# A change to a kernel

A Trainium2 kernel in raw Bass. Each change is traced through the code before it is run; then its result is given, and at the end why.

## The inputs

From the reference program:

~~~python
D_MODEL = 1024
BATCH = 1
SEQ = 512
DEPTH = 1
DEC_BATCH = 8
DEC_SEQ = 1
PAST_LEN = 2048
PAGE_SIZE = 128
N_HEADS = 8
HEAD_DIM = 128
N_KV_HEADS = 2
Q_GROUP = N_HEADS // N_KV_HEADS
ATTN_WIDTH = N_HEADS * HEAD_DIM
IDX_HEADS = 16
IDX_DIM = 64
TOPK_MAX = 256
Q_BLOCK = 128
D_INNER = 2 * D_MODEL
SSM_HEAD_DIM = 64
SSM_HEADS = D_INNER // SSM_HEAD_DIM
SSM_GROUPS = 8
HEADS_PER_GROUP = SSM_HEADS // SSM_GROUPS
D_STATE = 128
CONV_W = 4
CONV_DIM = D_INNER + 2 * SSM_GROUPS * D_STATE
CHUNK = 128
D_FF = -(-(-(-8 * D_MODEL // 3)) // 256) * 256
EPS = 1e-6
SPLIT_SIZES = (ATTN_WIDTH, N_KV_HEADS * HEAD_DIM, N_KV_HEADS * HEAD_DIM,
               IDX_HEADS * IDX_DIM, IDX_DIM, IDX_HEADS,
               D_INNER, CONV_DIM, SSM_HEADS, D_MODEL, D_MODEL)
D_IN_PROJ = (ATTN_WIDTH + 2 * N_KV_HEADS * HEAD_DIM + IDX_HEADS * IDX_DIM + IDX_DIM + IDX_HEADS
             + D_INNER + CONV_DIM + SSM_HEADS + 2 * D_MODEL)
F32 = jnp.float32
~~~

The reference program's inputs, by name, type and shape:

~~~text
x_prompt: float32 [1, 512, 1024]
x_sample: float32 [8, 1, 1024]
cache_k: float32 [1, 160, 128, 2, 128]
cache_v: float32 [1, 160, 128, 2, 128]
cache_idx_k: float32 [1, 160, 128, 64]
state_ssm: float32 [1, 8, 32, 64, 128]
state_conv: float32 [1, 8, 3, 4096]
page_table: int32 [8, 16]
norm1_w: float32 [1, 1024]
w_in: float32 [1, 1024, 10864]
idx_ln_w: float32 [1, 64]
idx_ln_b: float32 [1, 64]
conv_w: float32 [1, 4, 4096]
conv_b: float32 [1, 4096]
dt_bias: float32 [1, 32]
a_log: float32 [1, 32]
d_skip: float32 [1, 32]
ssm_norm_w: float32 [1, 2048]
w_attn_br: float32 [1, 1024, 1024]
w_ssm_br: float32 [1, 2048, 1024]
w_out: float32 [1, 1024, 1024]
norm2_w: float32 [1, 1024]
w_ffn_gate: float32 [1, 1024, 2816]
w_ffn_up: float32 [1, 1024, 2816]
w_ffn_down: float32 [1, 2816, 1024]
normf_w: float32 [1024]
~~~

## The kernel

This version passes the check below. Parts that the changes do not touch are left out, as marked.

~~~python
from contextlib import ExitStack
import concourse.bass as bass
from concourse import mybir
from concourse.alu_op_type import AluOpType as ALU
ACT = mybir.ActivationFunctionType
AX = mybir.AxisListType
# ... lines 7 to 12 stand in the diff
NB = 8
T = SEQ + NB
TH = T // 2
KT = D // P
# ... lines 17 to 19 left out
PAST = 2048
PAGE = 128
NPG = PAST // PAGE
NG = 8
NS = 128
# ... lines 25 to 27 left out
TOPK = 256
TOPK_P = 128
EPS = 1e-6
LOW = -3.0e38
MASK = -1.0e30
OPEN = 1
# ... lines 34 to 41 left out
NK = 1043
# ... lines 43 to 50 left out
def build(nc, x_prompt, x_sample, cache_k, cache_v, cache_idx_k, state_ssm, state_conv, page_table,
# ... lines 52 to 56 left out
    with ExitStack() as ctx:
        def sb(name, shape, dt=F32):
            return ctx.enter_context(nc.sbuf_tensor(name, shape, dt))
        sems = {}
        def S(name):
            if name not in sems:
                sems[name] = ctx.enter_context(nc.semaphore(name))
            return sems[name]
# ... lines 65 to 67 left out
        work = sb("work", [P, 16384])
        ssm_o = sb("ssm_o", [P, 16, T])
        ring = sb("ring", [P, NSLOT, KT, 2 * P])
        cst = sb("cst", [P, NK])
# ... lines 72 to 79 left out
        ps = ctx.enter_context(nc.psum_tensor("ps", [P, 8, 512], F32))
        ident, ones = cst[:, K_ID:K_ID + P], cst[:, K_ONE:K_ONE + P]
        blk64, tri, cbias = cst[:, K_BLK:K_BLK + P], cst[:, K_TRI:K_TRI + P], cst[:, K_CB:K_CB + P]
# ... lines 83 to 105 left out
        smp, k1 = W(keep, PAST + 1)
        sel_idx, k1 = W(k1, TOPK)
        small, k1 = W(k1, T)
        dtT = small[0:32, :]
        acT, k1 = W(k1, T)
# ... lines 111 to 132 left out
        drelu, at = W(at, 16)
# ... lines 134 to 137 left out
        dsc, at = W(at, NB * 2 * 8)
# ... lines 139 to 164 left out
        PB = [(4, 0), (4, 128), (4, 256), (5, 0), (5, 128), (5, 256), (6, 0), (6, 128), (6, 256), (6, 384)]
        amx = sb("amx", [P, 4])
        anm = sb("anm", [P, 4])
        asum = sb("asum", [P, 4])
        rt = sb("rt", [P, 5])
# ... lines 170 to 176 stand in the diff
        def R(off, *shape):
# ... lines 178 to 188 left out
        st, sa = W(sa, 2, NB, NS)
        Y, sa = W(sa, 2, T)
        th, sa = W(sa, 2, T)
        thz, sa = W(sa, 2, T)
        sqg, sa = W(sa, 2, T)
# ... lines 194 to 210 left out
        def G(*shape):
            nonlocal so
            n = 1
            for d in shape:
                n *= d
            v = smallg[:, so:so + n]
            so += n
            if len(shape) == 2:
                v = v.rearrange("p (a b) -> p a b", b=shape[1])
            if len(shape) == 3:
                v = v.rearrange("p (a b c) -> p a b c", b=shape[1], c=shape[2])
            return v
        cw = G(24)
        dtg, atg = G(4, 4), G(4, 4)
        sct = G(4, 24)
# ... lines 226 to 233 stand in the diff
        KV, da = W(da, 2, 16, 256)
# ... lines 235 to 240 left out
        pos, da = W(da, 16)
# ... lines 242 to 272 left out
        sq2s[0] = sq2s[1] = [sq2[:, 0, :], sq2[:, 1, :]]
# ... lines 274 to 279 stand in the diff
        GM_SLOTS = [0, 1, 2, 5]
# ... lines 281 to 295 left out
        SUMS_MIX, SUMS_XN, SUMS_HID = 0, 16, 32
# ... lines 297 to 303 stand in the diff
        POS_READ, LROW_READY, DEXP_DONE, PTD_READY = 1, 2, 3, 4
# ... lines 305 to 345 left out
        def load(sp, slot, src, freed=None, col=0):
# ... lines 347 to 386 left out
        def root_norm(act, e, n):
            act.wait_ge(S("norm_summed"), e + 1)
            for rows, cols in ((P, slice(0, 4)), (NB, slice(4, 5))):
                act.activation(rt[0:rows, cols], ps[0:rows, 6, cols], ACT.Sqrt, scale=1.0 / n,
                               bias=eps[0:rows, 0:1]).then_inc(S("norm_root"), 1)
# ... lines 392 to 414 left out
        def rms_dve(v, i, e, w_col):
            recip_norm(v, e)
            v.wait_ge(S("norm_copied"), 2 * e + 2)
            for k in range(KT):
                v.scalar_tensor_tensor(xn[:, k, :], xT[:, k, :], vec[:, w_col + k:w_col + k + 1], rbcs[i],
# ... lines 420 to 426 stand in the diff
            sp.sem_inc(S("sout_out"), OPEN)
            sp.dma_start(cst[:, 0:2 * P], consts[:, 0:2 * P]).then_inc(S("ident_in"), 16)
# ... lines 429 to 435 stand in the diff
                r += n
            sp.dma_start(tapload, conv_w[0].rearrange("i (n p) -> (i n) p", p=P)).then_inc(S("vecs_in"), 16)
            with nc.allow_non_contiguous_dma(reason="a few small vectors"):
                for i, v in enumerate((dt_bias, a_log)):
                    sp.dma_start(hvec[0:32, i:i + 1], v[0].rearrange("(p o) -> p o", o=1)).then_inc(S("vecs_in"), 16)
                for i, v in enumerate((idx_ln_w, idx_ln_b)):
                    for h in range(2):
                        sp.dma_start(ilv[64 * h:64 * h + 64, i:i + 1],
                                     v[0].rearrange("(p o) -> p o", o=1)).then_inc(S("vecs_in"), 16)
                sp.dma_start(dskload[0:2, 0:16], d_skip[0].rearrange("(j k) -> k j", k=2)).then_inc(S("vecs_in"), 16)
# ... lines 446 to 455 left out
                load(sp, 3 + s, w_block(w_in, (3 + s) * 256), N_QKV + 2 * s + 2)
# ... lines 457 to 467 stand in the diff
            sp.wait_ge(S("kvtok_copied"), 5)
# ... lines 469 to 493 left out
            def store_state(g):
                sp.wait_ge(S("state_new"), 2 * g + 2)
                for j in range(2):
                    sp.dma_start(ssm_sample[0].rearrange("b (j h) p n -> (h p) j b n", h=2)[
                        :, bass.ds(2 * g + j, 1)].rearrange("p o b n -> p (o b) n"), st[:, j]).then_inc(S("state_out"), 16)
            def store_conv(g):
                sp.wait_ge(S("ctok_ready"), g + 1)
                for o, c, n in ((0, 256 * g, 256), (256, DI + P * g, P), (384, DI + NG * P + P * g, P)):
                    sp.dma_start(conv_prompt[0, 0][:, bass.ds(c, n)], ctok[0:3, o:o + n]).then_inc(S("ctok_out"), 16)
                    sp.dma_start(conv_sample[0, :, 2, :][:, bass.ds(c, n)], ctok[3:11, o:o + n]).then_inc(S("ctok_out"), 16)
            def store_prompt_state(g):
                sp.wait_ge(S("sout_ready"), g + 1)
                sp.dma_start(ssm_prompt[0, 0].rearrange("h p n -> (h p) n").rearrange("(j q) n -> q j n", q=P)[
                    :, bass.ds(2 * g, 2)], sout).then_inc(S("sout_out"), 16)
            for _ in group_weights(0):
# ... lines 509 to 516 stand in the diff
            load_conv(0)
# ... lines 518 to 520 left out
            def group_io(g, more, last=False):
# ... lines 522 to 529 left out
                if not last:
                    sp.wait_ge(S("state_out"), 32 * g + 32)
# ... lines 532 to 544 left out
            def load_sbr(it, freed):
                load(sp, SBR_SLOTS[it][0], w_block(w_ssm_br, it * 256), freed[0])
                load(sp, SBR_SLOTS[it][1], w_block(w_ssm_br, it * 256, k0=D), freed[1])
# ... lines 548 to 553 stand in the diff
            sp.wait_ge(S("h_done"), 4 * NG)
# ... lines 555 to 560 stand in the diff
            for it in range(4):
# ... lines 562 to 578 left out
            for p in range(1, 4):
                for i, slot in enumerate(DOWN_SLOTS[p % 2]):
                    load_after(sp, Q_DOWN - 1 if p == 1 else Q_DOWN + p - 2, slot,
                               w_block(w_ffn_down, 256 * p, k0=D * i, kt=(8, 8, 6)[i]))
            for b in range(4):
                sp.wait_ge(S("y_ready"), 2 * b + 2)
# ... lines 585 to 591 stand in the diff
            sp.wait_ge(S("sout_out"), 16 * NG + OPEN)
        @block.tensor
        def _(pe):
# ... lines 595 to 609 left out
            def decode_scores(pe):
# ... lines 611 to 646 left out
            pe.sem_inc(S("idx_done"), TILE)
            for name in ("dec_done", "p_turned", "o_done", "logits_done"):
                pe.sem_inc(S(name), OPEN)
            pe.wait_ge(S("ident_in"), 16)
            for b in range(4):
# ... lines 652 to 654 left out
                for k in range(KT):
                    mm = pe.transpose(ps[:, 2 * (b % 2) + k // 4, (k % 4) * P:(k % 4 + 1) * P],
                                      xtok[:, b, k * P:(k + 1) * P], ident)
                mm.then_inc(S("x_turned"), 1)
            pe.wait_ge(S("xs_in"), 16)
            for k in range(KT):
                mm = pe.transpose(ps[:, 5, k * NB:(k + 1) * NB], xstok[0:NB, k * P:(k + 1) * P], ident[0:NB, 0:NB])
# ... lines 662 to 669 stand in the diff
                      stop=True).then_inc(S("tensor_mark"), 1)
# ... lines 671 to 680 left out
            pe.transpose(ps[0:NPG, 6, 0:NB], pgf[0:NB, 0:NPG], ident[0:NB, 0:NB]).then_inc(S("tensor_mark"), 1)
# ... lines 682 to 717 left out
            for b in range(5):
                n, bank = (P, 5 + b % 2) if b < 4 else (NB, 5)
# ... lines 720 to 724 left out
            def group_tile(g, i, k0=0, k1=KT):
                s, j = i // 2, i % 2
                if k0:
                    pass
                elif i == 2:
                    pe.wait_ge(S("bc_in"), 32 * g + 32)
                elif j == 0:
                    pe.wait_ge(w_in_slot[s], 16 * (g + F_SSM[s]) + 16)
                dense(pe, 6 * g + N_SSM + i, j, block_of(s, j), xns, k0=k0, k1=k1)
# ... lines 734 to 741 left out
            def values(i, kv):
                for b in range(4):
                    pe.wait_ge(S("p_ready"), 4 * i + b + 1)
                    for c in range(b + 1):
                        n = AT[b] // P + c
                        bank, col = PB[n]
# ... lines 748 to 777 left out
            def step_aux(g, prev):
# ... lines 779 to 782 left out
                for i in range(4):
                    mm = pe.transpose(ps[0:11, 5, i * P:(i + 1) * P], raw[:, i, SEQ:SEQ + 11], ident)
                mm.then_inc(S("ctok_done"), 1)
                for i in range(4):
                    mm = pe.transpose(ps[:, 4, i * 24:(i + 1) * 24], scl[:, i * P:(i + 1) * P], ident[0:24, 0:24])
                if prev:
# ... lines 789 to 794 stand in the diff
            def step_turn(g, prev):
                pe.wait_ge(S("ctok_ready"), g + 1)
                pe.wait_ge(S("silu_done"), 4 * g + 3)
                for c in range(4):
                    pe.transpose(ps[:, 5, c * P:(c + 1) * P], xc[:, 2, c * P:(c + 1) * P], ident)
# ... lines 800 to 823 left out
            def step_y(g, c):
# ... lines 825 to 835 left out
                                  start=False, stop=True)
# ... lines 837 to 847 stand in the diff
                if prev:
                    spread_norm(pe, g)
                step_turn(g, prev)
                D(2)
                step_decode(g)
# ... lines 853 to 860 stand in the diff
                    D(5, 5, 8)
                step_y(g, 2)
                step_y(g, 3)
                if not more:
# ... lines 865 to 871 stand in the diff
                group(g, True, True)
            group(NG - 1, True, False)
# ... lines 874 to 879 stand in the diff
            def sbr(it, j):
# ... lines 881 to 883 left out
                dense(pe, SBR_TILES[it] + j, j, block_of(slots[0], j) + block_of(slots[1], j),
# ... lines 885 to 895 stand in the diff
            pe.wait_ge(S("norm_copied"), 2 * NG + 2)
            pe.wait_ge(S("decode_read"), POS_READ)
            pe.wait_ge(S("vector_mark"), QK_NEW_READY)
            pe.matmul(ps[0:64, 7, TOPK:TOPK + 1], qk_new.rearrange("p b h -> p (b h)"), ones[:, 0:1],
# ... lines 900 to 985 left out
            def head(q, sums=None):
# ... lines 987 to 1045 left out
        def _(act):
# ... lines 1047 to 1130 left out
            for b in range(5):
                n, bank = (P, 5 + b % 2) if b < 4 else (NB, 5)
                act.wait_ge(S("kv_turned"), b + 1)
                act.activation(kvtok[0:n, b, :], ps[0:n, bank, :], ACT.Copy).then_inc(S("kvtok_copied"), 1)
            with act.Fori(0, NH // 2) as k:
                for i in (2 * k, 2 * k + 1):
                    for b in range(4):
                        act.wait_ge(S("neg_max"), 4 * i + b + 1)
                        l = lg[:, AT[b]:AT[b] + EXT[b]]
                        act.activation(l, l, ACT.Exp, scale=SCALE, bias=anm[:, b:b + 1],
                                       accum_out=asum[:, b:b + 1]).then_inc(S("exp_done"), 1)
# ... lines 1142 to 1150 left out
            def tile_in(g, i):
# ... lines 1152 to 1158 left out
                else:
                    j = i - 4
                    z = ssm_o[:, bass.ds(2 * g + j, 1), :].rearrange("p o (h t) -> p (o h) t", h=2)
                    act.activation(two(thz[:, j, :]), tile_out(j), ACT.Tanh, scale=0.5).then_inc(S("thz_ready"), 1)
                    act.activation(z, tile_out(j), ACT.Copy, scale=0.5).then_inc(S("dense_read"), 1)
            def gate_ahead(i):
                if i < 2:
                    act.wait_ge(S("ctok_done"), NG)
# ... lines 1167 to 1176 stand in the diff
                    act.wait_ge(S("y_done"), 4 * g)
                abc = decays[c % 2]
                for r in range(4):
                    act.activation(M2[:, c % 2, r * P:(r + 1) * P], abc[:, r * P:(r + 1) * P], ACT.Relu, scale=-1.0,
                                   bias=atg[:, c, r:r + 1]).then_inc(S("E_relu"), 1)
                act.activation(Cx2[:, c % 2, :], abc, ACT.Exp).then_inc(S("abc_read"), 1)
                act.wait_ge(S("E_relu"), 16 * g + 4 * c + 4)
                act.activation(M2[:, c % 2, :], M2[:, c % 2, :], ACT.Exp, scale=-1.0).then_inc(S("E_ready"), 1)
                if c < 2 or more:
                    act.wait_ge(S("abc_read"), 4 * g + c + 1)
# ... lines 1187 to 1191 left out
            def group(g, prev, more):
                for i in range(4):
                    act.wait_ge(S("cw_ready"), 3 * g + 3)
                    act.activation(xc[:, i, 0:SEQ], raw[:, i, 0:SEQ], ACT.Identity, scale=cw[:, 5 * i:5 * i + 1],
                                   bias=cw[:, 5 * i + 4:5 * i + 5]).then_inc(S("tap0"), 1)
# ... lines 1197 to 1255 left out
            act.wait_ge(S("sout_out"), 16 * NG - 16 + OPEN)
            act.activation(sout, ps[:, 4, P:3 * P].rearrange("p (j n) -> p j n", n=P), ACT.Copy).then_inc(S("sout_ready"), 1)
            def gate_tile(n, j, free):
# ... lines 1259 to 1261 left out
                act.activation(two(gate[:, j, :]), tile_out(j), ACT.Tanh, scale=0.5).then_inc(S("dense_read"), 1)
            def sbr(it, j):
                act.wait_ge(S("dense_done"), SBR_TILES[it] + 1 + j)
                if it:
# ... lines 1266 to 1276 stand in the diff
            for b in range(NB):
# ... lines 1278 to 1282 left out
            act.wait_ge(S("tensor_mark"), LK_TURNED)
            act.activation(lrow[0:64, :], ps[0:64, 7, 0:TOPK + 1], ACT.Copy).then_inc(S("decode_read"), 1)
            act.wait_ge(S("vector_mark"), DMAX_READY)
            act.activation(lrow[0:64, :], lrow[0:64, :], ACT.Exp, scale=SCALE, bias=dmax,
                           accum_out=dsum).then_inc(S("decode_read"), 1)
# ... lines 1288 to 1325 left out
            for i in range(11):
# ... lines 1327 to 1334 left out
                for j in range(2):
# ... lines 1336 to 1338 left out
                    act.activation(gate[:, j, :], h[j], ACT.Tanh, scale=0.5).then_inc(S("gate_read"), 1)
# ... lines 1340 to 1348 left out
                    act.activation(dst[:, h * 512:(h + 1) * 512], ps[0:n, 2 * (b % 2) + h, :], ACT.Copy).then_inc(S("y_ready"), 1)
# ... lines 1350 to 1356 stand in the diff
            for b in range(5):
                v.wait_ge(S("norm_squared"), b + 1)
                dst, src = (sqsum[:, b * P:(b + 1) * P], sqx[b % 2]) if b < 4 else (sqsum[:, SEQ:T], sqxs)
                v.tensor_reduce(dst, src.rearrange("p k t -> p t k"), AX.X, ALU.add).then_inc(S("squares_added"), 1)
# ... lines 1361 to 1365 left out
            chain = Chain(v, S("dt_steps"))
# ... lines 1367 to 1434 left out
            for b in (1, 2, 3):
                d = sc[:, X0[b] + b * P:X0[b] + (b + 1) * P]
                v.scalar_tensor_tensor(d, cbias, -LOW / -MASK, d, ALU.mult, ALU.add).then_inc(S("sc_ready"), 1)
            v.wait_ge(S("sc_ready"), 3)
# ... lines 1439 to 1445 stand in the diff
                    v.wait_ge(S("dec_done"), OPEN + 2 * k + o + 1)
                    v.wait_ge(S("dsc_ready"), OPEN + 2 * k + o)
                    v.scalar_tensor_tensor(drs.rearrange("p (a h) -> p a h", h=IH),
                                           ps[:, 6 + o, 0:P].rearrange("p (a h) -> p a h", h=IH), 0.0,
                                           wbc[:, bass.ds(k, 1), :].broadcast_to((P, 8, IH)),
                                           ALU.max, ALU.mult).then_inc(S("drs_done"), 1)
                    v.wait_ge(S("drs_done"), OPEN + 2 * k + o + 1)
                    v.tensor_reduce(dsc[:, bass.ds(16 * k + 8 * o, 8)], drs.rearrange("p (a h) -> p a h", h=IH),
                                    AX.X, ALU.add).then_inc(S("dsc_ready"), 1)
            def prompt_round(r):
                for b in (1, 2, 3):
                    v.wait_ge(S("top_cut"), OPEN + 3 * r)
                    v.sem_inc(S("pad"), 1)
# ... lines 1459 to 1461 left out
                    v.sem_inc(S("pad"), 1)
# ... lines 1463 to 1475 left out
            with v.Fori(0, NH) as i:
                for b in range(4):
                    if b == 0:
                        v.wait_ge(S("p_turned"), OPEN + 4 * i)
                    v.wait_ge(S("logits_done"), OPEN + 4 * i + b + 1)
                    v.sem_inc(S("pad"), 1)
                    mask = cbias if b == 0 else sc[:, X0[b]:X0[b] + EXT[b]]
                    v.tensor_tensor_reduce(lg[:, AT[b]:AT[b] + EXT[b]], ps[:, b, 0:EXT[b]], mask, 1.0, LOW,
                                           ALU.add, ALU.max, amx[:, b:b + 1]).then_inc(S("logits_read"), 1)
                    v.wait_ge(S("logits_read"), OPEN + 4 * i + b + 1)
# ... lines 1486 to 1492 left out
            v.wait_ge(S("o_done"), OPEN + NH)
# ... lines 1494 to 1516 stand in the diff
                    v.wait_ge(S("dense_read"), 6 * g + N_SSM + 5 + j)
                    z = ssm_o[:, bass.ds(2 * g + j, 1), :].rearrange("p o t -> p (o t)")
# ... lines 1519 to 1525 left out
            def group(g, prev, more):
                if prev:
                    v.wait_ge(S("abc_read"), 4 * g)
                    v.wait_ge(S("Y_ready"), 2 * g)
# ... lines 1530 to 1535 stand in the diff
                        for i in (2 * pair, 2 * pair + 1):
                            v.wait_ge(S("tap%d" % (t - 1)), 4 * g + i + 1)
                            v.scalar_tensor_tensor(xc[:, i, 0:SEQ], raw[:, i, t:t + SEQ], cw[:, 5 * i + t:5 * i + t + 1],
                                                   xc[:, i, 0:SEQ], ALU.mult,
# ... lines 1540 to 1552 stand in the diff
                for c in range(2):
                    v.tensor_tensor(xdt[:, 2 * c:2 * c + 2, :].rearrange("p c (r q) -> p c r q", q=64),
                                    ps[:, 6 + c, :].rearrange("p (c r q) -> p c r q", r=4, q=64),
                                    dtg[:, 2 * c:2 * c + 2, :].unsqueeze(3).broadcast_to((P, 2, 4, 64)),
                                    ALU.mult).then_inc(S("xdt_ready"), 1)
                v.wait_ge(S("wexp_ready"), g + 1)
                v.wait_ge(S("xdt_ready"), 2 * g + 2)
# ... lines 1560 to 1566 stand in the diff
                v.wait_ge(S("bcast_done"), 2 * g + 1)
                for j in range(2):
# ... lines 1569 to 1575 left out
                    v.tensor_tensor(st[:, j], st[:, j], t2, ALU.add).then_inc(S("state_new"), 1)
                v.wait_ge(S("bcast_done"), 2 * g + 2)
                for j in range(2):
# ... lines 1579 to 1581 left out
                    v.tensor_tensor(t2, ps[:, 4:6, :].rearrange("p k (b n) -> p (k b) n", n=NS), st[:, j],
                                    ALU.mult).then_inc(S("C_used"), 1)
                    v.wait_ge(S("C_used"), 2 * g + j + 1)
                    v.tensor_reduce(ys[:, j, :], t2, AX.X, ALU.add).then_inc(S("ys_ready"), 1)
# ... lines 1586 to 1592 stand in the diff
                    v.wait_ge(S("y_done"), 4 * g + c + 1)
# ... lines 1594 to 1596 left out
                    else:
                        v.tensor_tensor(hT.rearrange("p (r q) -> p r q", q=64), hT.rearrange("p (r q) -> p r q", q=64),
                                        ealast_all[:, bass.ds(4 * g, 4), c:c + 1].broadcast_to((P, 4, 64)),
# ... lines 1600 to 1609 stand in the diff
                    v.wait_ge(S("ys_ready"), 2 * g + j + 1)
                    v.scalar_tensor_tensor(Y[:, j, SEQ:T], xc[:, j, SEQ:T], cw[:, 20 + j:21 + j], ys[:, j, :],
                                           ALU.mult, ALU.add).then_inc(S("Y_sum"), 1)
                for j in range(2):
                    v.wait_ge(S("Y_sum"), 4 * g + 2 * j + 2)
                    v.wait_ge(S("z_ready"), 2 * g + j + 1)
# ... lines 1616 to 1621 stand in the diff
                group(g, True, True)
# ... lines 1623 to 1625 left out
            def gated(it, *js):
                for j in js or (0, 1):
                    v.wait_ge(S("dense_read"), SBR_TILES[it] + 1 + j)
                    m = mix[:, 2 * it + j, :]
# ... lines 1630 to 1636 stand in the diff
                                   ALU.subtract).then_inc(S("dpg_ready"), 1)
            v.wait_ge(S("aux_done"), NG + 1)
            v.tensor_tensor(qk_new.rearrange("p b (g h) -> p g h b", g=2),
                            qkvs[:, 0:8, :].rearrange("p (g h) b -> p g h b", g=2),
                            qkvs[:, 8:10, :].unsqueeze(2).broadcast_to((P, 2, 4, NB)), ALU.mult).then_inc(S("vector_mark"), 1)
            gated(0)
            v.wait_ge(S("decode_read"), POS_READ)
            v.wait_ge(S("dpg_ready"), 2)
            chain(v.tensor_scalar(posc, pos, float(PAST - 1), None, ALU.min))
            v.tensor_scalar(gone, pos, PAST - 0.5, MASK, ALU.is_gt, ALU.mult).then_inc(S("dpg_ready"), 1)
# ... lines 1647 to 1753 left out
            def hidden(i):
# ... lines 1755 to 1757 left out
                for j in range(2):
                    v.wait_ge(S("combined"), 5 * q + MADE_C12 + j)
                    ins = v.scalar_tensor_tensor(hid[:, 2 * i + j, :], hid[:, 2 * i + j, :], 0.5, stages[j], ALU.mult, ALU.mult)
# ... lines 1761 to 1918 left out
~~~

## The check

Each version is built for the chip and then run in the instruction-level simulator with its race detector on. The run must end, and the outputs must be finite and agree with the reference within bounds. A version can fail by a data race, a semaphore race, a deadlock, NaN or inf, wrong values, a read of memory that it has not written, or a refusal by the build. The simulator fills memory that was never written with NaN and refuses most reads of bytes that still belong to an earlier tile.

## Change 1, to the kernel above

~~~diff
--- before.py
+++ after.py
@@ -7,6 +7,7 @@
 F32 = mybir.dt.float32
 I32 = mybir.dt.int32
 U32 = mybir.dt.uint32
+BF16 = mybir.dt.bfloat16
 P = 128
 D = 1024
 SEQ = 512
@@ -170,7 +171,17 @@
         idxT = sb("idxT", [P, 24], I32)
         gidx = sb("gidx", [P, 16], U32)
         m8 = sb("m8", [P, 3, 8])
-        scratch = nc.dram_tensor("decode_scores", (NB, PAST), F32, kind="Internal").ap()
+        rank_rows = nc.dram_tensor("key_ranks", (NB, PAST), BF16, kind="Internal").ap()
+        sel = sel_idx
+        score = sel[:, 0:136].rearrange("p (b k) -> p b k", k=17)
+        cand, counts, enough = [sel[:, 136 + 24 * i:160 + 24 * i].rearrange("p (j b) -> p j b", b=NB) for i in range(3)]
+        digit, step, found, keep_n, sign = [sel[:, 208 + 8 * i:216 + 8 * i] for i in range(5)]
+        found_i, step_i, cand_i = found.bitcast(I32), step.bitcast(I32), cand.bitcast(I32)
+        above = small[:, 0:204].bitcast(BF16).rearrange("p (j b k) -> p j b k", b=NB, k=17)
+        above_1 = above[:, 0]
+        codes = sb("codes", [P, 16, 3], I32)
+        units_of = sb("units_of", [P, 16])
+        other = sb("other", [P, 2])
         iqslot = [ikt3, ikt1]
         decay_rows = nc.dram_tensor("decay_rows", (4, 32, P), F32, kind="Internal").ap()
         ring_flat = ring[:].rearrange("p s k c -> p (s k c)")[:, 3 * SLOT:]
@@ -226,8 +237,6 @@
         sc0, sc1, sc2, sc3 = G(4, NB), G(4, NB), G(4, NB), G(4, NB)
         xdts, ys = G(2, NB), G(2, NB)
         wexp = G(4, 4)
-        dm8 = G(8)
-        dix = sb("dix", [NB, 8], U32)
         pgb32 = sb("pgb32", [P, P], I32)
         mix, da = W(0, KT, T)
         hid, _ = W(0, FT, T)
@@ -274,6 +283,14 @@
         sqsums = [sqsum, sqsum, gate[:, 0, :]]
         rbcs = [rbc, rbc, gate[:, 1, :]]
         raw_flat = raw.rearrange("p i t -> p (i t)")
+        over, tied, rank = [raw_flat[:, 136 * i:136 * i + 136].rearrange("p (b k) -> p b k", k=17) for i in range(3)]
+        own, first_key, last_new = raw_flat[:, 408:440], raw_flat[:, 440:472], raw_flat[:, 472:480]
+        over_t, tied_t = raw_flat[:, 480:608], raw_flat[:, 608:736]
+        restart, slot_c = raw_flat[:, 736:864], raw_flat[:, 864:866]
+        need, row = raw_flat[:, 866:874], raw_flat[:, 874:938].bitcast(BF16)
+        hits = raw_flat[:, 938:954]
+        ranks = [smp[:, 0:D].bitcast(BF16)] + [st[:, 0].rearrange("p b n -> p (b n)").bitcast(BF16)]
+        marks = [t.rearrange("p j t -> p (j t)")[:, 0:D].bitcast(BF16) for t in (th, sqg)]
         gates_ahead = [raw_flat[:, 2 * T:3 * T], raw_flat[:, 3 * T:4 * T], thz[:, 0, :], thz[:, 1, :],
                        gate[:, 0, :], gate[:, 1, :]]
         SBR_SLOTS = [(0, 1), (3, 4), (0, 1), (3, 4)]
@@ -297,7 +314,7 @@
         DONE_6, DONE_7, DONE_2, DONE_5, DONE_3, DONE_4 = 1, 2, 3, 4, 5, 6
         MADE_U2, MADE_U4, MADE_C22, MADE_C12, MADE_C21 = 1, 2, 3, 4, 5
         VECS_TURNED, IK_MEAN, PAGES_TURNED, IK_VAR, PAGES_SPREAD, TOK_TURNED = 1, 2, 3, 4, 5, 6
-        WBC_DONE, IK_TURNED, POS_TURNED, LK_TURNED, DP_TURNED, DVALUES_DONE = 7, 8, 9, 10, 11, 12
+        WBC_DONE, IK_TURNED, LK_TURNED, DP_TURNED, DVALUES_DONE = 7, 8, 9, 10, 11
         EPS_SET, IQ_ZERO, PAGES_F, DT_ABS, IK_SQ_IN, PAGEST, HEADS_MASKED = 1, 2, 3, 4, 5, 6, 7
         GIDX_READY, IK_READY, IDX_ZERO, WK_READY, MASK_READY, RAW_ZERO = 8, 9, 10, 11, 12, 13
         QK_NEW_READY, ROWS_READY, LK_READY, DMAX_READY, DP_READY, DO_READY = 14, 15, 16, 17, 18, 19
@@ -420,7 +437,7 @@
                                        ALU.mult, ALU.mult).then_inc(S("norm_ready"), 1)
         def load_decays(eng, g, c):
             eng.dma_start(decays[c % 2], decay_rows[c:c + 1, bass.ds(4 * g, 4), :].rearrange("o r l -> (o r l)")
-                          .partition_broadcast(P)).then_inc(S("decays_in%d" % (c % 2)), 16)
+                          .partition_broadcast(P)).then_inc(S("spread_in%d" % (c % 2)), 16)
         block = ctx.enter_context(nc.Block())
         @block.sync
         def _(sp):
@@ -429,7 +446,7 @@
             for b in range(4):
                 sp.dma_start(xtok[:, b, :], x_prompt[0, b * P:(b + 1) * P, :]).then_inc(S("x%d_in" % b), 16)
             sp.dma_start(xstok[0:NB, :], x_sample[:, 0, :]).then_inc(S("xs_in"), 16)
-            sp.dma_start(cst[:, 2 * P:NK], consts[:, 2 * P:NK]).then_inc(S("consts_in"), 16)
+            sp.dma_start(cst[:, 2 * P:NK], consts[:, 2 * P:NK]).then_inc(S("vecs_in"), 16)
             r = 0
             for v, n in ((norm1_w[0], 8), (norm2_w[0], 8), (normf_w, 8), (ssm_norm_w[0], 16), (conv_b[0], 32)):
                 sp.dma_start(vload[r:r + n, :], v.rearrange("(n p) -> n p", p=P)).then_inc(S("vecs_in"), 16)
@@ -457,11 +474,9 @@
             sp.wait_ge(S("ik_steps"), 2)
             sp.dma_start(iqsw[0:64].rearrange("p j b -> p (j b)"), iqs[64:P].rearrange("p j b -> p (j b)")).then_inc(S("iqs_swapped"), 16)
             sp.dma_start(iqsw[64:P].rearrange("p j b -> p (j b)"), iqs[0:64].rearrange("p j b -> p (j b)")).then_inc(S("iqs_swapped"), 16)
-            sp.wait_ge(S("dsc_ready"), OPEN + 16)
-            sp.dma_start(scratch.rearrange("b (o p k) -> p (b o) k", o=2, k=8),
-                         dsc.rearrange("p (a k) -> p a k", k=8)).then_inc(S("dsc_out"), 16)
-            sp.wait_ge(S("dsc_out"), 16)
-            sp.dma_start(smp[0:NB, 0:PAST], scratch).then_inc(S("smp_in"), 16)
+            sp.wait_ge(S("new_score"), 1)
+            with nc.allow_non_contiguous_dma(reason="eight scores"):
+                sp.dma_start(score[0:1, :, 16:17].rearrange("o b k -> o (b k)"), digit[0:NB, 0:1]).then_inc(S("new_score_in"), 16)
             sp.wait_ge(S("iktok_copied"), 2)
             sp.dma_start(ik_prompt[0, 0].rearrange("(b p) d -> p b d", p=P), iktok[:, 0:4, :]).then_inc(S("stored"), 16)
             sp.dma_start(ik_sample[0, :, 0], iktok[0:NB, 4, :]).then_inc(S("stored"), 16)
@@ -509,8 +524,8 @@
                 pass
             sp.wait_ge(S("tensor_mark"), TOK_TURNED)
             sp.dma_start(decay_rows.rearrange("c h l -> h c l"),
-                         acT[0:32, 0:SEQ].rearrange("h (c l) -> h c l", l=P)).then_inc(S("decays_out"), 16)
-            sp.wait_ge(S("decays_out"), 16)
+                         acT[0:32, 0:SEQ].rearrange("h (c l) -> h c l", l=P)).then_inc(S("rows_out"), 16)
+            sp.wait_ge(S("rows_out"), 16)
             for c in range(2):
                 load_decays(sp, 0, c)
             sp.wait_ge(S("o_done"), OPEN + NH)
@@ -548,6 +563,16 @@
             sp.dma_start(pgb32[:], page_table.rearrange("b n -> (b n)").partition_broadcast(P)).then_inc(S("pgb_in"), 16)
             group_io(NG - 1, False, last=True)
             load_sbr(0, (N_SBR + 2, N_SBR + 4))
+            sp.wait_ge(S("state_out"), 32 * NG)
+            sp.wait_ge(S("rank_ready"), 1)
+            sp.dma_start(rank_rows.rearrange("b (o p k) -> p (b o) k", o=2, k=8),
+                         row.rearrange("p (a k) -> p a k", k=8)).then_inc(S("rows_out"), 16)
+            sp.wait_ge(S("rows_out"), 32)
+            sp.wait_ge(S("abc_read"), 4 * NG)
+            def load_ranks(b):
+                sp.dma_start(ranks[b % 2], rank_rows[b].partition_broadcast(P)).then_inc(S("spread_in%d" % (b % 2)), 16)
+            for b in range(2):
+                load_ranks(b)
             store_prompt_state(NG - 1)
             sp.wait_ge(S("sout_out"), 16 * NG + OPEN)
             sp.wait_ge(S("y_done"), 4 * NG)
@@ -555,6 +580,9 @@
             sp.wait_ge(S("ys_ready"), 2 * NG)
             load_sbr(1, (None, None))
             load(sp, GM_SLOTS[3], w_block(w_in, C_GM + 768))
+            for b in range(2, NB):
+                sp.wait_ge(S("ranked"), 2 * (b - 2) + 2)
+                load_ranks(b)
             load_sbr(2, (N_SBR + 8, None))
             load_sbr(3, (N_SBR + 10, None))
             freed = ((N_SBR + 14, None), (None, None), (N_SBR + 16, None), (N_ATT + 2, N_ATT + 4))
@@ -585,7 +613,6 @@
                 sp.dma_start(y_prompt[0, b * P:(b + 1) * P, :], ytok[:, b, :]).then_inc(S("stored"), 16)
             sp.wait_ge(S("y_ready"), 10)
             sp.dma_start(y_sample[:, 0, :], ystok[0:NB, :]).then_inc(S("stored"), 16)
-            sp.wait_ge(S("smp_in"), 16)
             sp.wait_ge(S("stored"), 12 * 16)
             sp.wait_ge(S("ctok_out"), 96 * NG)
             sp.wait_ge(S("state_out"), 32 * NG)
@@ -662,8 +689,7 @@
             mm.then_inc(S("x_turned"), 1)
             pe.wait_ge(S("squares_added"), 5)
             sum_squares(pe, 0, sqsum)
-            pe.wait_ge(S("consts_in"), 16)
-            pe.wait_ge(S("vecs_in"), 16 * 13)
+            pe.wait_ge(S("vecs_in"), 16 * 14)
             pe.transpose(ps[:, 4, 0:72], vload[0:72, :], ident[0:72, 0:72])
             pe.transpose(ps[:, 4, 128:256], tapload, ident)
             pe.matmul(ps[:, 4, 256:272], cst[0:2, K_HALF:K_HALF + P], dskload[0:2, :], start=True,
@@ -789,6 +815,10 @@
                     for j in range(2):
                         mm = pe.transpose(ps[:, 4, P + j * P:P + (j + 1) * P], hT[:, j * P:(j + 1) * P], ident)
                 mm.then_inc(S("aux_done"), 1)
+            def count(i, bank, n):
+                pe.wait_ge(S("counts_ready"), i + 1)
+                pe.matmul(ps[:, bank, 0:n], ones, counts.rearrange("p j b -> p (j b)")[:, 0:n], start=True,
+                          stop=True).then_inc(S("counted"), 1)
             def step_norm(g):
                 pe.wait_ge(S("sqg_added"), g + 1)
                 sum_squares(pe, g + 1, sqg[:, 0, :])
@@ -837,11 +867,17 @@
                 pe.wait_ge(S("xw_ready"), g + 1)
                 pe.matmul(ps[:, 5, 256 * (c % 2):256 * (c % 2) + 256], Bt[:, c, :], xw[:, c, :],
                           start=True, stop=True).then_inc(S("y_done"), 1)
+            def rank_sums():
+                pe.wait_ge(S("counts_ready"), 2 * NG + 2)
+                pe.matmul(ps[:, 4, 0:32], tri, own, start=True, stop=True)
+                pe.matmul(ps[:, 4, 32:64], ones, own, start=True, stop=True)
+                pe.matmul(ps[:, 4, 64:72], ones, last_new, start=True, stop=True).then_inc(S("counted"), 1)
             def group(g, prev, more):
                 D = (lambda *a: group_tile(g + 1, *a)) if more else last_tile
                 D(0, 0, 4)
                 step_aux(g, prev)
                 D(0, 4, 8)
+                count(2 * g + 1, 7, 24)
                 if prev:
                     step_norm(g - 1)
                 D(1)
@@ -853,8 +889,11 @@
                 D(3)
                 step_cb(g)
                 D(4)
+                count(2 * g + 2, 4, 24)
                 step_y(g, 0)
                 D(5, 0, 4)
+                if not more:
+                    rank_sums()
                 step_y(g, 1)
                 D(5, 4, 5)
                 if more:
@@ -865,7 +904,9 @@
                     D(5, 5, 8)
             pe.wait_ge(S("o_read"), OPEN + NH)
             pe.wait_ge(S("vector_mark"), RAW_ZERO)
-            for i in range(2, 6):
+            group_tile(0, 2)
+            count(0, 7, 8)
+            for i in range(3, 6):
                 group_tile(0, i)
             group(0, False, True)
             with pe.Fori(1, NG - 1) as g:
@@ -874,6 +915,7 @@
             step_norm(NG - 1)
             spread_norm(pe, NG)
             pe.wait_ge(S("h_done"), 4 * NG)
+            pe.wait_ge(S("rank_ready"), 1)
             for j in range(2):
                 mm = pe.transpose(ps[:, 4, P + j * P:P + (j + 1) * P], hT[:, j * P:(j + 1) * P], ident)
             mm.then_inc(S("aux_done"), 1)
@@ -885,11 +927,7 @@
                       [ssm_o[:, k, :] for k in range(16)], ready=("ssm_ready", 0) if it + j == 0 else None)
             sbr(0, 0)
             sbr(0, 1)
-            pe.wait_ge(S("dtop_kept"), 4 * NG + OPEN)
             pe.wait_ge(S("sout_ready"), NG)
-            for o in range(2):
-                mm = pe.transpose(ps[:, 4, NB * o:NB * o + NB], sel_idx[0:NB, o * P:(o + 1) * P], ident[0:NB, 0:NB])
-            mm.then_inc(S("tensor_mark"), 1)
             sbr(1, 0)
             sbr(1, 1)
             sbr(2, 0)
@@ -1167,10 +1205,12 @@
                     act.wait_ge(S("dconv_done"), NG)
                 else:
                     act.wait_ge(S("z_ready"), 2 * NG)
+                if i == 4:
+                    act.wait_ge(S("counts_ready"), 2 * NG + 1)
                 act.wait_ge(S("dense_done"), N_SBR + i + 1)
                 act.activation(two(gates_ahead[i]), tile_out(i % 2), ACT.Tanh, scale=0.5).then_inc(S("dense_read"), 1)
             def chunk(g, c, more):
-                act.wait_ge(S("decays_in%d" % (c % 2)), 32 * g + 16 * (c // 2) + 16)
+                act.wait_ge(S("spread_in%d" % (c % 2)), 32 * g + 16 * (c // 2) + 16)
                 if c > 1:
                     act.wait_ge(S("y_done"), 4 * g + c - 1)
                 elif not isinstance(g, int) or g > 0:
@@ -1266,11 +1306,18 @@
                     act.wait_ge(S("mixed"), 2 * it)
                 act.activation(two(mix[:, 2 * it + j, :]), tile_out(j), ACT.Copy, scale=0.5).then_inc(S("dense_read"), 1)
             act.wait_ge(S("ssm_ready"), 2 * NG)
-            act.wait_ge(S("dtop_kept"), 4 * NG + OPEN)
+            def positions(b):
+                act.wait_ge(S("spread_in%d" % (b % 2)), 32 * NG + 16 * (b // 2) + 16)
+                for o in range(2):
+                    if b:
+                        act.wait_ge(S("ranked"), 2 * b + o - 1)
+                    act.activation(marks[o], ranks[b % 2], ACT.Sign, scale=-1.0, bias=slot_c[:, o:o + 1],
+                                   accum_out=hits[:, NB * o + b:NB * o + b + 1]).then_inc(S("ranked"), 1)
+            for b in range(NB):
+                positions(b)
+            act.wait_ge(S("decode_read"), POS_READ)
             sbr(0, 0)
             sbr(0, 1)
-            act.wait_ge(S("tensor_mark"), POS_TURNED)
-            act.activation(pos, ps[:, 4, 0:16], ACT.Copy).then_inc(S("decode_read"), 1)
             sbr(1, 0)
             sbr(1, 1)
             sbr(2, 0)
@@ -1350,7 +1397,7 @@
         @block.vector
         def _(v):
             v.sem_inc(S("idx_added"), HEAD)
-            for name in ("drs_done", "dsc_ready", "top_cut", "logits_read", "dtop_cut", "dtop_kept"):
+            for name in ("drs_done", "dsc_ready", "top_cut", "logits_read"):
                 v.sem_inc(S(name), OPEN)
             v.memset(eps[:], EPS).then_inc(S("vector_mark"), 1)
             v.memset(IQ, 0.0).then_inc(S("vector_mark"), 1)
@@ -1439,7 +1486,13 @@
             v.tensor_copy(wk, sc).then_inc(S("vector_mark"), 1)
             v.wait_ge(S("wbc_ready"), 2)
             chain(v.tensor_tensor(drelu[0:NB, :], drelu[0:NB, :], tok[0:NB, 4, 32:48], ALU.mult))
-            chain(v.tensor_reduce(smp[0:NB, PAST:PAST + 1], drelu[0:NB, :], AX.X, ALU.add))
+            v.memset(score[:, :, 16:17], LOW)
+            v.tensor_reduce(digit[0:NB, 0:1], drelu[0:NB, :], AX.X, ALU.add).then_inc(S("new_score"), 1)
+            for s in range(16):
+                v.memset(units_of[:, s:s + 1], 2.0 ** (30 - 2 * s))
+            chain(v.tensor_scalar(other[:, 0:1], ident[:, 0:1], -LOW, LOW, ALU.mult, ALU.add))
+            for j in range(3):
+                v.tensor_scalar(codes[:, :, j], units_of[:], j + 1.0, 2130706432.0, ALU.mult, ALU.min)
             v.wait_ge(S("vector_mark"), WK_READY)
             def decode_sums(k):
                 for o in range(2):
@@ -1494,23 +1547,77 @@
             v.memset(raw[:, :, 0:3], 0.0).then_inc(S("vector_mark"), 1)
             v.wait_ge(S("vector_mark"), RAW_ZERO)
             v.wait_ge(S("cwg_ready"), 12)
-            def top(g, *pieces):
-                best, row = dm8[0:NB, :], smp[0:NB, :]
-                for piece in pieces:
-                    r = piece // 3
-                    if piece % 3 == 0:
-                        v.wait_ge(S("dtop_cut"), 4 * g + r + OPEN)
-                        v.sem_inc(S("pad"), 1)
-                        v.max(best, row).then_inc(S("dtop_max"), 1)
-                    elif piece % 3 == 1:
-                        v.wait_ge(S("dtop_max"), 4 * g + r + 1)
-                        v.wait_ge(S("dtop_kept"), 4 * g + r + OPEN)
-                        v.sem_inc(S("pad"), 1)
-                        v.max_index(dix[:], best, row).then_inc(S("dtop_index"), 1)
-                    else:
-                        v.match_replace(row, best, row, -3.3e38).then_inc(S("dtop_cut"), 1)
-                        v.wait_ge(S("dtop_index"), 4 * g + r + 1)
-                        v.tensor_copy(sel_idx[0:NB, bass.ds(32 * g + 8 * r, 8)], dix[:]).then_inc(S("dtop_kept"), 1)
+            def chosen(ins, g, n):
+                ins.then_inc(S("digits"), 1)
+                v.wait_ge(S("digits"), 12 * g + n)
+            def sign_search():
+                v.wait_ge(S("new_score_in"), 16)
+                v.wait_ge(S("dsc_ready"), OPEN + 16)
+                chain(v.tensor_copy(score[:, :, 0:16], dsc.rearrange("p (b k) -> p b k", k=16)))
+                chain(v.tensor_scalar(above_1, score, 0.0, None, ALU.is_ge))
+                v.tensor_reduce(counts[:, 0], above_1, AX.X, ALU.add).then_inc(S("counts_ready"), 1)
+            def sign_found():
+                v.wait_ge(S("counted"), 1)
+                chain(v.tensor_scalar(enough[:, 0], ps[:, 7, 0:NB], float(TOPK), None, ALU.is_ge))
+                v.tensor_scalar(sign, enough[:, 0], 2.0, -1.0, ALU.mult, ALU.add)
+                chain(v.tensor_scalar(keep_n, enough[:, 0], float(TOPK - (PAST + 2 - TOPK)), float(PAST + 2 - TOPK), ALU.mult, ALU.add))
+                turn_scores()
+                chain(v.memset(found, 0.0))
+            def turn_scores():
+                chain(v.tensor_tensor(score, score, sign.unsqueeze(2).broadcast_to((P, NB, 17)), ALU.mult))
+                chain(v.tensor_scalar(score[:, :, 16], score[:, :, 16], ident[:, 0:1], other[:, 0:1], ALU.mult, ALU.add))
+            def search(g, h):
+                n = 6 * h
+                chosen(v.tensor_tensor(cand_i, found_i.unsqueeze(1).broadcast_to((P, 3, NB)),
+                                       codes[:, bass.ds(2 * g + h, 1), :].rearrange("p o j -> p (o j)").unsqueeze(2).broadcast_to((P, 3, NB)),
+                                       ALU.bitwise_or), g, n + 1)
+                for j in range(3):
+                    ins = v.tensor_tensor(above[:, j], score, cand[:, j].unsqueeze(2).broadcast_to((P, NB, 17)), ALU.is_ge)
+                chosen(ins, g, n + 2)
+                v.tensor_reduce(counts, above, AX.X, ALU.add).then_inc(S("counts_ready"), 1)
+            def search_found(g, h, bank):
+                n = 6 * h
+                v.wait_ge(S("counted"), 2 * g + h + 2)
+                chosen(v.tensor_tensor(enough, ps[:, bank, 0:24].rearrange("p (j b) -> p j b", b=NB),
+                                       keep_n.unsqueeze(1).broadcast_to((P, 3, NB)), ALU.is_ge), g, n + 3)
+                chosen(v.tensor_reduce(digit, enough.rearrange("p j b -> p b j"), AX.X, ALU.add), g, n + 4)
+                chosen(v.tensor_scalar(step_i, digit, units_of[:, bass.ds(2 * g + h, 1)], None, ALU.mult), g, n + 5)
+                chosen(v.tensor_tensor(found_i, found_i, step_i, ALU.bitwise_or), g, n + 6)
+            def rank_keys():
+                turn_scores()
+                chain(v.tensor_tensor(found, found, sign, ALU.mult))
+                limit = found.unsqueeze(2).broadcast_to((P, NB, 17))
+                v.tensor_tensor(over, score, limit, ALU.is_gt)
+                chain(v.tensor_tensor(tied, score, limit, ALU.is_equal))
+                for i, t in enumerate((over, tied)):
+                    v.tensor_reduce(own[:, 16 * i:16 * i + 16].rearrange("p (b o) -> p b o", o=2),
+                                    t[:, :, 0:16].rearrange("p b (o k) -> p b o k", o=2), AX.X, ALU.add)
+                v.tensor_copy(last_new, over[:, :, 16]).then_inc(S("counts_ready"), 1)
+                chain(v.tensor_reduce(slot_c[:, 0:1], tri, AX.X, ALU.add))
+                v.tensor_scalar(slot_c[:, 1:2], slot_c[:, 0:1], -1.0, P + P + 0.5, ALU.mult, ALU.add)
+                chain(v.tensor_scalar(slot_c[:, 0:1], slot_c[:, 0:1], -1.0, P + 0.5, ALU.mult, ALU.add))
+                r3 = restart.rearrange("p (a k) -> p a k", k=8)
+                chain(v.memset(restart, 1.0))
+                chain(v.memset(r3[:, :, 0:1], 0.0))
+            def rank_found():
+                v.wait_ge(S("counted"), 2 * NG + 2)
+                chain(v.tensor_tensor(first_key, ps[:, 4, 0:32], own, ALU.subtract))
+                odd = first_key.rearrange("p (t b o) -> p t b o", t=2, o=2)[:, :, :, 1]
+                total = ps[:, 4, 32:64].rearrange("p (t b o) -> p t b o", t=2, o=2)
+                chain(v.tensor_tensor(odd, odd, total[:, :, :, 0], ALU.add))
+                chain(v.tensor_reduce(need, total[:, 0], AX.X, ALU.add))
+                chain(v.tensor_tensor(need, need, ps[:, 4, 64:72], ALU.add))
+                chain(v.tensor_scalar(need, need, -1.0, float(TOPK), ALU.mult, ALU.add))
+                for i, (t, c) in enumerate(((over, over_t), (tied, tied_t))):
+                    keys = t[:, :, 0:16].rearrange("p b (o k) -> p b o k", o=2)
+                    head = keys[:, :, :, 0]
+                    chain(v.tensor_tensor(head, head, first_key[:, 16 * i:16 * i + 16].rearrange("p (b o) -> p b o", o=2), ALU.add))
+                    chain(v.tensor_copy(rank[:, :, 0:16], t[:, :, 0:16]))
+                    chain(v.tensor_copy(c.rearrange("p (b k) -> p b k", k=16), rank[:, :, 0:16]))
+                    chain(v.tensor_tensor_scan(c, restart, c, 0.0, ALU.mult, ALU.add))
+                chain(v.tensor_tensor(tied_t.rearrange("p (b k) -> p b k", k=16), tied_t.rearrange("p (b k) -> p b k", k=16),
+                                      need.unsqueeze(2).broadcast_to((P, NB, 16)), ALU.min))
+                v.tensor_tensor(row, tied_t, over_t, ALU.add).then_inc(S("rank_ready"), 1)
             def z_gate(g):
                 for j in range(2):
                     v.wait_ge(S("thz_ready"), 2 * g + j + 1)
@@ -1530,6 +1637,7 @@
                 v.tensor_copy(cw, cwg[:, bass.ds(g, 1), :].rearrange("p o t -> p (o t)")).then_inc(S("cw_ready"), 1)
                 v.tensor_copy(dtg, tok[:, 0:4, bass.ds(4 * g, 4)]).then_inc(S("cw_ready"), 1)
                 v.tensor_copy(atg, actok[:, :, bass.ds(4 * g, 4)]).then_inc(S("cw_ready"), 1)
+                search(g, 0)
                 v.wait_ge(S("cw_ready"), 3 * g + 3)
                 for pair in range(2):
                     for t in range(1, 4):
@@ -1540,13 +1648,13 @@
                                                    ALU.add).then_inc(S("tap%d" % t if t < 3 else "conv_done"), 1)
                 v.tensor_tensor(wexp, alast_all[:, bass.ds(4 * g, 4), :].rearrange("p r c -> p c r"), atg,
                                 ALU.subtract).then_inc(S("wdiff"), 1)
+                search_found(g, 0, 7)
                 if prev:
                     recip_norm(v, g)
                 for i in range(4):
                     v.wait_ge(S("th_ready"), 4 * g + i + 1)
                     v.scalar_tensor_tensor(xc[:, i, :], th[:, i % 2, :], 1.0, xc[:, i, :], ALU.add,
                                            ALU.mult).then_inc(S("silu_done"), 1)
-                top(g, 0)
                 if prev:
                     norm(g - 1)
                 v.wait_ge(S("turned"), g + 1)
@@ -1560,7 +1668,6 @@
                 v.tensor_tensor(xw.rearrange("p c (r q) -> p (c r) q", q=64), xdt.rearrange("p c (r q) -> p (c r) q", q=64),
                                 wexp.rearrange("p c r -> p (c r)").unsqueeze(2).broadcast_to((P, 16, 64)),
                                 ALU.mult).then_inc(S("xw_ready"), 1)
-                top(g, 1, 2)
                 v.wait_ge(S("silu_done"), 4 * g + 4)
                 v.tensor_tensor(xdts, xc[:, 0:2, SEQ:T], dts_all[:, bass.ds(2 * g, 2), :], ALU.mult).then_inc(S("xdts_ready"), 1)
                 v.wait_ge(S("xdts_ready"), g + 1)
@@ -1586,7 +1693,10 @@
                 v.wait_ge(S("cb_done"), g + 1)
                 v.tensor_tensor(CBm, ps[:, 5, :].rearrange("p (c l) -> p c l", l=P),
                                 tri.unsqueeze(1).broadcast_to((P, 4, P)), ALU.mult).then_inc(S("CBm_ready"), 1)
-                top(g, 3, 4, 5, 6, 7, 8)
+                search(g, 1)
+                search_found(g, 1, 4)
+                if not more:
+                    rank_keys()
                 for c in range(4):
                     if c == 3 and more:
                         z_gate(g + 1)
@@ -1600,10 +1710,8 @@
                                         ALU.mult).then_inc(S("h_decayed"), 1)
                         v.wait_ge(S("h_decayed"), 3 * g + c)
                         v.tensor_tensor(hT, hT, inc, ALU.add).then_inc(S("h_done"), 1)
-                    if c == 0:
-                        top(g, 9, 10)
-                    if c == 1:
-                        top(g, 11)
+                    if c == 0 and not more:
+                        rank_found()
                 for j in range(2):
                     v.scalar_tensor_tensor(Y[:, j, 0:SEQ], xc[:, j, 0:SEQ], cw[:, 20 + j:21 + j], ps[:, 6 + j, :],
                                            ALU.mult, ALU.add).then_inc(S("Y_sum"), 1)
@@ -1616,6 +1724,8 @@
                     v.tensor_tensor(Y[:, j, :], Y[:, j, :], ssm_o[:, bass.ds(2 * g + j, 1), :].rearrange("p o t -> p (o t)"),
                                     ALU.mult).then_inc(S("Y_ready"), 1)
             v.wait_ge(S("tok_copied"), 4)
+            sign_search()
+            sign_found()
             z_gate(0)
             group(0, False, True)
             with v.Fori(1, NG - 1) as g:
@@ -1630,7 +1740,8 @@
                     gt = gates_ahead[2 * it + j] if it < 3 else gate[:, j, :]
                     v.scalar_tensor_tensor(m, gt, 1.0, m, ALU.add, ALU.mult).then_inc(S("mixed"), 1)
             v.wait_ge(S("pgb_in"), 16)
-            v.wait_ge(S("dtop_kept"), 4 * NG + OPEN)
+            v.wait_ge(S("ranked"), 2 * NB)
+            v.tensor_scalar(pos, hits, 0.5, PAST / 2.0, ALU.mult, ALU.add).then_inc(S("decode_read"), 1)
             chain(v.tensor_scalar(pgb.rearrange("p b j -> p (b j)"), pgb32[:], float(PAGE), None, ALU.mult))
             v.tensor_copy(dpg[:, :, 0:1], pgb[:, :, 0:1]).then_inc(S("dpg_ready"), 1)
             v.scalar_tensor_tensor(dpg[:, :, 1:NPG], pgb[:, :, 1:NPG], -float(PAGE), pgb[:, :, 0:NPG - 1], ALU.add,
~~~

### Trace

1. Hunks in order.
- BF16 name; DRAM `rank_rows` replaces `scratch`; views of `sel_idx` and `small`; new `codes`, `units_of`, `other`.
- `dm8` and `dix` leave. Views over `raw_flat` 0:954, `smp`, `st[:,0]`, `th`, `sqg`.
- `POS_TURNED` leaves. `decays_in*` becomes `spread_in*`, `decays_out` becomes `rows_out`, and `consts_in` joins `vecs_in`.
- SP: the dsc round trip leaves, an eight-score DMA enters, then rank store and rank loads.
- PE: `count` in banks 7 and 4, `rank_sums` in bank 4, no position transposes.
- ACT: extra wait in `gate_ahead(4)`, `positions`.
- DVE: `top` leaves; sign search, 16 two-bit digits, ranks and `pos` enter.

2. View sizes. In `sel`: score 0:136, cand 136:160, counts 160:184, enough 184:208, and five 8-wide fields ending at 248 of 256. `above` is 204 words = 408 bf16 = 3·8·17. In `raw_flat`: over/tied/rank to 408, own to 440, first_key to 472, last_new to 480, scans to 736, restart to 864, slot_c to 866, need to 874, row 64 words = 128 bf16 to 938, hits to 954. The saved gates start at 2T = 1040. Nothing collides.

3. Renamed semaphores. `vecs_in` had 13 DMAs: five vectors, taps, two, four and dsk. The constants make 14, and PE waits for 16·14, the full total. `rows_out` is awaited at 16 and then 32, each before the next DMA. Each `spread_in` parity receives 32 per group, 256 in all; rank row b is awaited at 256 + 16(b//2) + 16. SP issues the first ranks after `abc_read` 4NG, so all decay loads have landed and been read. Row b≥2 waits `ranked` ≥ 2(b-2)+2, which follows both reads of that buffer. No partial sum can satisfy a wait.

4. New score. DVE memsets column 16 to LOW, then reduces into `digit[0:NB,0:1]` with `new_score`. The DMA writes partition 0 only. The DVE queue is strict FIFO and the increment sits on the later instruction. `sign_search` waits `new_score_in` before any use or before `digit` is reused. The DMA has [8,1] against [1,8], eight elements each side; whether the builder wants equal shapes is not shown.

5. Does a count disagree? `counts_ready`: sign 1; search(g,h) gives 2g+h+2; `rank_keys` gives 18. PE `count(i)` waits i+1: count(0) at 1, count(1) at 2, count(2) at 3, count(16) at 17, `rank_sums` at 18 = 2NG+2. `counted` follows: 1, 2g+2, 2g+3, 18. `digits` grows by 12 per group; search(g,1) starts at 12g+7. First, middle (g=3: 8, 9) and last trips agree.

6. Does PE order make a cycle? PE waits for search(g,0) after D(0,4,8). DVE issues it near the start of its group, behind only Y and abc of g-1. DVE then waits at `search_found(g,0,7)`, before `recip_norm`; PE performs `step_norm` after the count. For h=1, search follows `CBm`, which needs step_cb; PE has issued it before D(4). ACT `gate_ahead(4)` waits for 17, while its tile already lies after step_cb. `rank_found` comes after chunk 0, and PE places `rank_sums` after step_y(g,0) and before step_y(g,1). No cycle appears in the printed order.

7. PSUM banks. Bank 7 held Y; DVE's `Y_sum` reads precede search(g,0) on the same queue. The next writes there wait `norm_recip` 2g+2 (`spread_norm`, with `prev`) or `silu_done` 4g+3 (`step_turn`), both after `search_found`. Bank 4 held step_decode products; the C reads precede search(g,1). The next write is either `rank_sums` after 18 or the next step_aux, whose own wait lines are left out. The final hT transposes gained `wait_ge(S("rank_ready"), 1)`, closing the read of bank 4 by `rank_found`. The three start=True matmuls in one bank are each complete alone; clearing bits leaves data intact, as the Trainium skill's PSUM page says.

8. Digit arithmetic. Units are 2^(30-2s), exact in fp32. Step 0 has codes 0x40000000 and twice 0x7F000000 after the clamp, so the digit is 0 or 1 for ordinary scores. Later codes OR disjoint bits: 0x70000000, 0x7C000000, 0x7F000000, and NaN patterns would require scores near 1e38. OR on int32 is raw-bit, and `step_i` is digit times power of two, exact.

9. Negative side. With fewer than 256 nonnegative scores the scores are negated and keep_n = 1794 = 2049+1-256, the right order statistic from the other end. The padding stays LOW: 3e38·0 + LOW; partition 0 uses other = 0. `rank_keys` turns scores back and gives limit = found·sign. Right.

10. Ranks. `tri` keeps l ≥ s for CBm, so as lhsT it gives an inclusive prefix over partitions; subtracting `own` makes it exclusive. Odd halves add the even half's total, matching key = 1024o+8p+k. `restart` is 0 at each k=0, so the scan starts from the head, which carries the offset. `need` = 256 − over − new over. Ranks are at most 256, exact in bf16. The row sum of tri is P−p, giving slots p+0.5 and p+128.5. `hits`·0.5+1024 counts keys of rank ≤ slot; an absent 256th gives 2048, caught by PAST−0.5. Column order NB·o+b matches the removed transposes.

11. In-place pair: slot_c column 1 reads column 0, then column 0 is rewritten. Both read the chained reduction, and the instruction that rewrites column 0 itself reads exactly that column. Units memsets are read after the chained `other` instruction, a later one on that queue.

12. Buffers reused late. `ranks[1]` lies over st: SP waits `state_out` 32NG and `rank_ready`, after DVE's last st use. `marks` over th and sqg: ACT waits `ssm_ready` 2NG, which comes after PE's sum of sqg. Each mark rewrite waits `ranked` 2b+o−1, e.g. b=1,o=0 waits 1. Among raw's earlier readers in the last group, the PE transposes precede step_cb, whose `cb_done` DVE has awaited. Mix may overwrite hits; ACT waits `decode_read` POS_READ, incremented by DVE's pos instruction, before sbr(0,0).

13. `above` over `small`: dtT was transposed before `tok_copied` 4. The added ACT wait at 17 suggests protection of a shared area, and `rank_keys` does not touch `above`. `dsc` must now survive through attention until `sign_search`; the layout of `lg`, `thz` and `dsc` is left out, as are possible hidden waits on `smp_in` or `consts_in`. The original top read of smp shows no printed wait on `smp_in`, so one may sit in a left-out line. This remains a risk, not a finding.

14. Operands: one PSUM input per DVE instruction, bf16 outputs in SBUF, 4-byte PSUM writes by PE only. The accumulator of Sign is fp32 in hits.

15. Forecast: no printed line produces a fault. The riskiest new access is the late read of `dsc`, with `dsc_ready` OPEN+16 closing its writes but its lifetime resting on unseen offsets; next is bank 4 in `rank_found`, closed by the added `rank_ready` wait. A race over an aliased buffer would be the likeliest way to fail, but a pass is expected.

Verdict before the run: it passes the check (chance of passing: 71 in 100).

### Result

The version passed the check. It also gave the right result on a Trainium2 chip.

## Why change 1 passed

A near version produced NaN or inf:

~~~text
NonfiniteError: work has 17408 nonfinite elements, 100%
~~~

From that version to this one:

~~~diff
--- before.py
+++ after.py
@@ -291,5 +291,5 @@
         hits = raw_flat[:, 938:954]
         ranks = [smp[:, 0:D].bitcast(BF16)] + [st[:, 0].rearrange("p b n -> p (b n)").bitcast(BF16)]
-        marks = th.rearrange("p j t -> p (j t)")[:, 0:D].bitcast(BF16)
+        marks = [t.rearrange("p j t -> p (j t)")[:, 0:D].bitcast(BF16) for t in (th, sqg)]
         gates_ahead = [raw_flat[:, 2 * T:3 * T], raw_flat[:, 3 * T:4 * T], thz[:, 0, :], thz[:, 1, :],
                        gate[:, 0, :], gate[:, 1, :]]
@@ -569,4 +569,5 @@
                          row.rearrange("p (a k) -> p a k", k=8)).then_inc(S("rows_out"), 16)
             sp.wait_ge(S("rows_out"), 32)
+            sp.wait_ge(S("abc_read"), 4 * NG)
             def load_ranks(b):
                 sp.dma_start(ranks[b % 2], rank_rows[b].partition_broadcast(P)).then_inc(S("spread_in%d" % (b % 2)), 16)
@@ -1309,5 +1310,7 @@
                 act.wait_ge(S("spread_in%d" % (b % 2)), 32 * NG + 16 * (b // 2) + 16)
                 for o in range(2):
-                    act.activation(marks, ranks[b % 2], ACT.Sign, scale=-1.0, bias=slot_c[:, o:o + 1],
+                    if b:
+                        act.wait_ge(S("ranked"), 2 * b + o - 1)
+                    act.activation(marks[o], ranks[b % 2], ACT.Sign, scale=-1.0, bias=slot_c[:, o:o + 1],
                                    accum_out=hits[:, NB * o + b:NB * o + b + 1]).then_inc(S("ranked"), 1)
             for b in range(NB):
@@ -1490,5 +1493,5 @@
             chain(v.tensor_scalar(other[:, 0:1], ident[:, 0:1], -LOW, LOW, ALU.mult, ALU.add))
             for j in range(3):
-                v.tensor_scalar(codes[:, :, j], units_of[:], j + 1.0, 2139095040.0, ALU.mult, ALU.min)
+                v.tensor_scalar(codes[:, :, j], units_of[:], j + 1.0, 2130706432.0, ALU.mult, ALU.min)
             v.wait_ge(S("vector_mark"), WK_READY)
             def decode_sums(k):
~~~

The easiest break was the clamp on the digit codes. For slot 0, `units_of` holds 2^30, so j = 1 and j = 2 give 2^31 and 3·2^30, both above the int32 range, and `ALU.min` sets the result. The near version clamped at 2139095040, which is 0x7F800000. `search` ORs that into a zero `found_i`, and the same bits read as fp32 through `cand` are +inf.

The comparison into `above[:, j]` reads `cand[:, j]` broadcast to (P, NB, 17), that is 128·8·17 = 17408 elements. This matches "17408 nonfinite elements, 100%". The message names only `work`, so this instruction is the likely one.

With 2130706432 the pattern is 0x7F000000, about 1.7e38 and finite. It still lies above every real score, so the digit stays 0 or 1. A later NaN pattern would need scores of that size; padding stays LOW because `turn_scores` rebuilds column 16.

The near diff also adds the `abc_read` wait, the `ranked` waits and a second marks buffer. The message says nothing about those; what each prevents is not run separately.

The trace in hindsight. The forecast was right. Step 8 decided the point that the near version failed on: it recounted the first codes as 0x40000000 and "twice 0x7F000000" and tied NaN patterns to huge scores. It did not say that a cap of 0x7F800000 would be inf, and step 15 ranked `dsc` lifetime and bank 4 as riskier.



Steps 3 and 12 also cover the `abc_read` wait and the `ranked` waits that the near diff adds. Step 13 rested on left-out lines (`dsc` aliasing, hidden waits on `smp_in` or `consts_in`), and its reading of the wait at 17 was a guess. Step 4 left the DMA's shape match open. The pass settles both for the simulator, and the build accepted the DMA.

To carry over. Where a search builds float candidates from integer bit patterns, compute the largest pattern at the first digit after its clamp and read it as fp32: it must stay below 0x7F800000, or the check meets inf.
